# A change to a kernel

A Trainium2 kernel in raw Bass. Each change is traced through the code before it is run; then its result is given, and at the end why.

## The inputs

From the reference program:

~~~python
D_MODEL = 1024
BATCH = 1
SEQ = 256
DEPTH = 2
N_MIXERS = 4
ALPHA = (2 * DEPTH) ** 0.25
BETA = (8 * DEPTH) ** -0.25
LN_EPS = 1e-5
ML_HEADS = 4
ML_DV = D_MODEL // ML_HEADS
ML_DK = ML_DV // 2
ML_CHUNK = 64
ML_IN = 2 * ML_HEADS * ML_DK + 2 * D_MODEL + 4 * ML_HEADS
GLA_HEADS = 4
GLA_DK = D_MODEL // 2 // GLA_HEADS
GLA_DV = D_MODEL // GLA_HEADS
GLA_RANK = 16
GLA_TAU = 16.0
GLA_CHUNK = 32
GLA_IN = 2 * GLA_HEADS * GLA_DK + 2 * D_MODEL + 2 * GLA_RANK
LRU_WIDTH = D_MODEL
LRU_BLOCKS = 4
LRU_BW = LRU_WIDTH // LRU_BLOCKS
CONV_WIDTH = 4
LRU_C = 8.0
LRU_IN = 2 * LRU_WIDTH
MLA_HEADS = 8
MLA_NOPE = 128
MLA_ROPE = 64
MLA_DV = 128
MLA_Q_RANK = 384
MLA_KV_RANK = 256
MLA_IN = MLA_Q_RANK + MLA_KV_RANK + MLA_ROPE
ROPE_THETA = 10000.0
Q_BLOCK = 128
N_EXPERTS = 16
EXPERT_FF = 1024
CAPACITY_FACTOR = 2
N_MLSTM = (DEPTH - 0 + N_MIXERS - 1) // N_MIXERS
N_GLA = (DEPTH - 1 + N_MIXERS - 1) // N_MIXERS
N_LRU = (DEPTH - 2 + N_MIXERS - 1) // N_MIXERS
HEAD_DIM = 64
def setup_inputs(seed=0):
    out = dict(first_inputs(seed))
    for name, value in second_inputs(seed + 1).items():
        if name != "x":
            out[name + "_2"] = value
    for name, value in third_inputs(seed + 2).items():
        if name != "x":
            out[name + "_3"] = value
    return out
def setup_inputs(seed=0):
    import zlib
    import numpy as np
    out = dict(_drawn_inputs(seed))
    spreads = {}
    factors = {'mlstm_norm_g': 3.41,
     'gla_norm_g': 3.893,
     'l0_norm_g_2': 4.005,
     'l0_nsa_gate_b_2': 5.298,
     'l0_cmp_pe_k_2': 8.0,
     'mem_norm_g_2': 8.0,
     'pool_scale_3': 2.822,
     'c_w_in_3': 5.794,
     'c_w_out_3': 5.714,
     'rel_bias_3': 8.0,
     'final_norm_3': 2.789}
    for name, (base, spread) in spreads.items():
        noise = np.random.default_rng([zlib.crc32(name.encode()), seed]).standard_normal(out[name].shape)
        drawn = base * np.exp(spread * noise) if base else spread * noise
        out[name] = jnp.asarray(drawn.astype(out[name].dtype))
    for name, factor in factors.items():
        out[name] = (out[name] * factor).astype(out[name].dtype)
    return out
~~~

## The kernel

This version passes the check below. Parts that the changes do not touch are left out, as marked.

~~~python
import math
from contextlib import ExitStack, contextmanager
import numpy as np
import concourse.bass as bass
from concourse import mybir
F32 = mybir.dt.float32
F32R = mybir.dt.float32r
I32 = mybir.dt.int32
ALU = mybir.AluOpType
ACT = mybir.ActivationFunctionType
AX = mybir.AxisListType.X
P = 128
T = 256
TT = T // P
D = 1024
DC = D // P
BANK = 512
SLOTS = 6
SLOT = 4096
NEG = -1e30
# ... lines 21 to 26 left out
E, CAP, FF = 16, 2 * T // 16, 1024
QUADS = E * CAP // P
EQ = P // CAP
HD = 64
# ... lines 31 to 34 left out
CONV_K = 31
# ... lines 36 to 63 left out
    own = np.where(p[None, :] <= p[:, None], 0.0, NEG)
# ... lines 65 to 83 left out
    bucket = np.where(dist < 16, dist, np.minimum(large, 31))
# ... lines 85 to 90 left out
        self.consts = consts
        self.layout, cols = const_layout()
# ... lines 93 to 105 left out
        self.work = self.place("work", [P, WORK])
# ... lines 107 to 111 left out
        self.small = self.place("small", [P, 640])
        self.small_i = self.place("small_integers", [P, 2], I32)
        self.keep = self.work[:, 4608:5120]
        self.ps = ctx.enter_context(nc.psum_tensor("accumulators", [P, 8, BANK], F32))
# ... lines 116 to 130 left out
        self.bias_stored = ctx.enter_context(nc.semaphore("bias_stored"))
# ... lines 132 to 188 left out
            def _(pool):
                pool.sem_clear(range(other[0].num, other[-1].num + 1))
            yield block, {n: mine[i] for i, n in enumerate(names)}
class Stream:
    def __init__(self, m, units, full, depth, first, group, parts, split=0, raw=None, shape=None):
# ... lines 194 to 196 left out
        self.ready_made = AHEAD if split else 0
# ... lines 198 to 216 left out
        for dst, src in self.parts(g, j, self.slot(j)):
            sp.dma_start(dst, src).then_inc(self.m.slot_loaded[self.slots[j % self.depth]], 16)
    def prefetch(self, sp, hold=None):
# ... lines 220 to 225 left out
    def load_rest(self, sp, after=None):
# ... lines 227 to 255 left out
    def quarter(self, k, low, width=BANK):
        return self.shape(self.m.quarters[:, (self.q0 + k) % 4, low, :], width)
# ... lines 258 to 263 left out
        high, raw = self.quarter(k, 0, width), self.raw(self.slot(j), k, width)
# ... lines 265 to 272 left out
        low, raw, high = self.quarter(k, 1, width), self.raw(self.slot(j), k, width), self.quarter(k, 0, width).bitcast(F32)
# ... lines 274 to 293 left out
    def next(self):
        q = self.m.queue
        i = q.index(self)
        return q[i + 1] if i + 1 < len(q) else None
class Order:
    def __init__(self, start, stop, c=None, given=None, made=None):
        self.start, self.stop, self.c, self.given, self.made = start, stop, c, given, made
# ... lines 301 to 360 left out
def transposed(m, n, src, dst, gain=None, low=None):
# ... lines 362 to 400 left out
def project(m, stream, n, lhs, z, early=None, late=None, rows=False):
# ... lines 402 to 420 left out
            def _(pool):
                row_steps(m, pool, s["row_steps"], norms, m.norm_rows[1])
# ... lines 423 to 467 left out
def follow(m, stream, sp):
    nxt = stream.next()
    if nxt:
        nxt.prefetch(sp, lambda: stream.wait_quarters(sp, stream.quarters))
class RmsTail:
    def __init__(self, m, scratch, gain=None, final=None, rows=None, out=None, eps=1e-6):
        self.m, self.gain, self.final, self.rows, self.out, self.eps = m, gain, final, rows, out, eps
        self.diagonal = [scratch[:, t * P:(t + 1) * P] for t in range(TT)]
        self.sums = m.small[:, 0:8].rearrange("p (r t h) -> p r t h", r=2, t=TT)
        self.rstd = m.small[:, 8:12].rearrange("p (r t) -> p r t", r=2)
        self.warm = m.small[:, 12:13]
# ... lines 479 to 514 left out
        def high(t, c):
            act.wait_ge(s["turned"], (DC * t + c) // 2 + 1)
            act.activation(self.m.xT_r[:, 0, c, t * P:(t + 1) * P], self.turn(t, c), ACT.Copy,
                           scale=gain[:, c:c + 1]).then_inc(s["high_moved"], 1)
# ... lines 519 to 577 left out
        def low(t, c):
            dve.wait_ge(s["high_moved"], (DC * t + c) // 2 * 2 + 2)
            dve.scalar_tensor_tensor(self.m.xT_r[:, 1, c, t * P:(t + 1) * P], self.turn(t, c), gain[:, c:c + 1],
                                     self.m.xT_r[:, 0, c, t * P:(t + 1) * P].bitcast(F32), ALU.mult, ALU.subtract).then_inc(s["low_moved"], 1)
# ... lines 582 to 613 left out
    def __init__(self, m, layer, i, norm, banks, into, scratch=None, eps=1e-5):
        self.m, self.norm, self.banks, self.into, self.eps = m, norm, banks, into, eps
        self.rows = m.norm_rows[i]
# ... lines 617 to 744 left out
def out_matmuls(m, stream, pe, s, chunks, lhs, bank, hidden=None):
# ... lines 746 to 770 left out
        tail.bank = 4
        @block.sync
        def _(sp):
            stream.load_rest(sp)
            tail.sync(sp, s)
            follow(m, stream, sp)
        @block.tensor
        def _(pe):
            out_matmuls(m, stream, pe, s, chunks, lhs, 0)
            tail.tensor(pe, s)
        @block.scalar
        def _(act):
            for i in range(stream.ready_made, chunks):
                stream.high_part(act, i // 8, i // 4 % 2, i % 4)
            stream.high_ahead(act)
            tail.warm_root(act, s)
            tail.scalar(act, s)
        @block.vector
        def _(dve):
            for i in range(stream.ready_made, chunks):
                stream.low_part(dve, i // 8, i // 4 % 2, i % 4, last=(i == chunks - 1))
            stream.low_ahead(dve)
            tail.vector(dve, s, lambda t, h: m.ps[:, 2 * t + h, :], 1.0, lambda eng: stream.wait_quarters(eng, chunks))
def lhs_x(m):
    return lambda part, c, t: m.xT_r[:, part, c, t * P:(t + 1) * P]
# ... lines 796 to 806 left out
MLSTM_UNITS = ((3072, 16), (0, 512), (512, 512), (1024, 512), (1536, 512), (2048, 512), (2560, 512))
def mlstm(m, in_stream, out_stream, gate_b, tail):
    GATES, Q, K, V, O = 0, 1, 2, 3, 5
    H, ar, w = ML_HEADS, m.arena, m.work
    ar_r, w_r = m.arena_r, m.work_r
    q, keys = ([ar_r[:, a + 1024 * p:a + 1024 * p + 1024].rearrange("p (h t) -> p h t", h=H) for p in range(2)] for a in (0, 2048))
# ... lines 813 to 822 left out
    rows = w[0:H, 4096:4096 + 4 * T].rearrange("p (d k t) -> p d k t", d=2, k=2)
# ... lines 824 to 834 left out
    spread = m.ps[:, 5, :].rearrange("p (d t) -> p d t", d=2)
# ... lines 836 to 842 left out
    def high(h, c):
        return m.work_r[:, (2 * h + c) * T:(2 * h + c + 1) * T]
    def low(h, c):
        return m.work_r[:, (DC + 2 * h + c) * T:(DC + 2 * h + c + 1) * T]
    proj = Projection(m, in_stream, ("gates", "split_turned", "split_turned", "head_rows", "head_rows", "row_sigmoid", "row_sigmoid"),
                      {GATES: (G, gb), Q: q, K: keys, V: v_parts[0], V + 1: v_parts[1], O: o[0], O + 1: o[1]}, width={GATES: NG})
    n, tiles = len(MLSTM_UNITS), -(-m.column_count // P)
# ... lines 850 to 857 left out
        def _(sp):
            sp.dma_start(gb, gate_b.rearrange("a b (h o) -> (a b h) o", o=1)).then_inc(s["bias_loaded"], 16)
            sp.dma_start(m.cst[:, P:], m.consts[:, P:m.cst.shape[1]]).then_inc(m.constants_loaded, 16)
            in_stream.load_rest(sp, {2: m.load_columns})
            follow(m, in_stream, sp)
# ... lines 863 to 1053 left out
                dve.tensor_scalar(rstd[h], mv[h].rearrange("p (t k) -> p t k", t=TT)[:, :, 1], 1e-5, None, ALU.add).then_inc(s["eps_added"], 1)
# ... lines 1055 to 1139 left out
        def _(act):
            for t, a, b, n in pieces:
                act.activation(z[:, t, b:b + n], z[:, t, b:b + n], func).then_inc(s["gate_ready"], 1)
        @block.vector
        def _(dve):
            for i, (t, a, b, n) in enumerate(pieces):
                dve.wait_ge(s["gate_ready"], i + 1)
                dve.tensor_tensor(z[:, t, a:a + n], z[:, t, a:a + n], z[:, t, b:b + n], ALU.mult).then_inc(s["steps"], 1)
def mixed_out(m, stream, z, chunks, tail, gains=None, low=None):
# ... lines 1149 to 1152 left out
    high = lambda c: m.work_r[:, c * T:(c + 1) * T]
    if low is None:
        low = lambda c: m.work_r[:, (n + c) * T:(n + c + 1) * T]
    transposed(m, n, lambda c, t: z[:, t, chunks[c]:chunks[c] + P], high, gain, low)
    project_out(m, stream, n, lambda part, c, t: (high, low)[part](c)[:, t * P:(t + 1) * P], tail)
def moe(m, stream, layer, tail, under=None):
    ar = m.arena
# ... lines 1160 to 1186 left out
    HALF = DC // 2
# ... lines 1188 to 1190 left out
    with m.stage("moe", "max_ready", "exp_ready", "steps", "aff_ready", "aff_turned", "pos_ready", "pos_turned", "sel_ready", "selg_ready",
# ... lines 1192 to 1194 left out
        def _(sp):
# ... lines 1196 to 1204 left out
            if stream.next():
# ... lines 1206 to 1211 stand in the diff
            def gather(q):
                pe.wait_ge(s["sel_ready"], 1 if q == 0 else 2)
                if q > 0:
                    pe.wait_ge(s["xin_vector"], HALF * q)
                    pe.wait_ge(s["xin_scalar"], HALF * q)
# ... lines 1217 to 1300 left out
            def xin_half(q):
                act.wait_ge(s["gathered"], 2 * q + 2)
                for c in range(HALF, DC):
                    act.activation(xin[:, c, q * P:(q + 1) * P], gathered_at(c), ACT.Identity, scale=g[:, c:c + 1],
                                   bias=b[:, c:c + 1]).then_inc(s["xin_scalar"], 1)
# ... lines 1306 to 1328 left out
        def _(dve):
            link = chain(dve, s["steps"])
            def xin_half(q):
                dve.wait_ge(s["gathered"], 2 * q + 1)
                for c in range(HALF):
                    dve.tensor_scalar(xin[:, c, q * P:(q + 1) * P], gathered_at(c), g[:, c:c + 1], b[:, c:c + 1], ALU.mult,
                                      ALU.add).then_inc(s["xin_vector"], 1)
# ... lines 1336 to 1358 left out
            link(dve.tensor_copy(pos, m.ps[:, 0, 0:2 * E].rearrange("p (t e) -> p t e", t=TT)))
# ... lines 1360 to 1369 stand in the diff
            dve.wait_ge(s["scatter_turned"], 1)
            dve.tensor_copy(scatter[:, 0:2].rearrange("p q t -> p (q t)"), m.ps[:, 6, :]).then_inc(s["scatter_moved"], 1)
            xin_half(2)
# ... lines 1373 to 1375 left out
            for q in range(QUADS):
                if q == 1:
                    dve.wait_ge(s["row_steps"], 2 * TT)
                if q > 0:
                    for t in range(TT):
                        for h in range(2):
# ... lines 1382 to 1387 stand in the diff
                dve.wait_ge(s["hidden_turned"], q + 1)
                dve.tensor_copy(hT.rearrange("p c n -> p (c n)"), turn).then_inc(s["hT_ready"], 1)
                if under and q == 0:
                    under.moved(dve, s)
                stream.wait_used(dve, q, DOWN)
                dve.tensor_copy(out[:, BANK:2 * BANK], down[:, BANK:2 * BANK]).then_inc(s["vector_half"], 1)
# ... lines 1394 to 1396 left out
def gla(m, in_stream, out_stream, gate_w, tail):
    LOW, Q, K, V, Z = 0, 1, 2, 3, 5
    H, DK, DV, R = 4, P, 2 * P, GLA_RANK
    ar, w = m.arena, m.work
    q, keys = (ar[:, a:a + 1024].rearrange("p (h t) -> p h t", h=H) for a in (0, 1024))
# ... lines 1402 to 1414 left out
    gain, bias = m.columns["gla_norm_g"], m.columns["gla_gate_b"]
# ... lines 1416 to 1424 left out
    def high(h, c):
        return m.work_r[:, (2 * h + c) * T:(2 * h + c + 1) * T]
    def low(h, c):
        return m.work_r[:, (DC + 2 * h + c) * T:(DC + 2 * h + c + 1) * T]
    out = m.ps[:, 7, :].rearrange("p (t n) -> p t n", t=TT)
    proj = Projection(m, in_stream, ("low_rank", "turned", "turned", "plain", "plain", "row_silu", "row_silu"),
                      {LOW: lowT, Q: q, K: keys, V: v[0], V + 1: v[1], Z: z[0], Z + 1: z[1]}, width={LOW: NL})
# ... lines 1432 to 1439 left out
    with m.stage("gla", *proj.names, "gate_w_loaded", "gate_w_scaled", "bias_ready", "gates_made", "sizes", "exp_out", "ln_out", "steps", "sums_ready",
# ... lines 1441 to 1443 left out
        def _(sp):
            for d in range(2):
                sp.dma_start(gw[of_way[d], :], gate_w[d]).then_inc(s["gate_w_loaded"], 16)
            in_stream.load_rest(sp)
            follow(m, in_stream, sp)
# ... lines 1449 to 1589 left out
        def _(dve):
# ... lines 1591 to 1626 left out
                dve.tensor_scalar(rstd[h], mv[h].rearrange("p (t k) -> p t k", t=TT)[:, :, 1], 1e-5, None, ALU.add).then_inc(s["eps_added"], 1)
# ... lines 1628 to 1641 left out
            def between(u, k):
# ... lines 1643 to 1662 left out
                if at == (6, 3):
# ... lines 1664 to 1674 stand in the diff
                added(dve.tensor_tensor(m.x[:, t, :], m.x[:, t, :], rows[:, 0, :], ALU.mult))
# ... lines 1676 to 1690 left out
def rms_turned(m, src, gain, rows, eps=1e-6):
# ... lines 1692 to 1739 left out
ROUND = 1.5 * 2.0 ** 23
# ... lines 1741 to 1751 stand in the diff
        self.late, self.early = w[:, 1024:2048], w[:, 5120:6144]
        self.kept = m.arena[:, 12288:13312]
        self.sin, self.cos, self.k, self.pos = (w[:, x:y] for x, y in ((0, 512), (512, 1024), (1024, 1536), (1536, 1792)))
        self.pos_i = m.place("positions", [P, T], I32, m.at["work"] + 4 * 2048)
        self.attn = [m.arena[:, 11520 + T * i:11520 + T * (i + 1)] for i in range(2)]
# ... lines 1757 to 1761 left out
    def sync(self, sp, s, q, j):
        if (q, j) == (0, 8):
# ... lines 1764 to 1769 stand in the diff
            else:
                at = 24 * (1 + (p - 2) // 4) + self.STEPS[(p - 2) % 4] + SLOTS
            if 24 * q + j == at:
# ... lines 1773 to 1780 stand in the diff
                pe.wait_ge(s["gate_done"], 1)
# ... lines 1782 to 1789 left out
        if j == 0 and q > 1:
            pe.wait_ge(s["kept"], q - 1)
# ... lines 1792 to 1806 left out
    def scalar(self, act, s, q):
# ... lines 1808 to 1822 left out
        if q == 3:
            act.wait_ge(s["hidden_turned"], QUADS)
            act.activation(self.attn[0], self.cos[:, 0:T], ACT.Sin).then_inc(s["tables_made"], 1)
            act.activation(self.attn[1], self.sin[:, 0:T], ACT.Sin, scale=m.const("freq")[:, 2:3]).then_inc(s["tables_made"], 1)
            act.wait_ge(s["kept"], 2)
            act.copy(self.kept, self.late).then_inc(s["passed_on"], 1)
# ... lines 1829 to 1836 left out
    def moved(self, dve, s):
# ... lines 1838 to 1843 stand in the diff
        dve.wait_ge(s["positions_loaded"], 16)
# ... lines 1845 to 1854 left out
        link(dve.tensor_tensor(cos, cos, k, ALU.add))
        for x in (cos, sin):
# ... lines 1857 to 1863 stand in the diff
        self.m, self.stream, self.kinds, self.places = m, stream, kinds, places
        self.widths, self.orders, self.cos, self.sin, self.tmp, self.half = width or {}, orders or {}, cos, sin, tmp, half
        self.scalar_count = [sum((k in self.SCALAR) + (k == "half_silu") for k in kinds[:u + 1]) for u in range(len(kinds))]
        self.vector_count = [sum(k in self.VECTOR for k in kinds[:u + 1]) for u in range(len(kinds))]
        self.swap_count = [sum(k == "swapped" for k in kinds[:u + 1]) for u in range(len(kinds))]
        self.rotated_count = [sum(k in ("swapped", "paired") for k in kinds[:u + 1]) for u in range(len(kinds))]
# ... lines 1870 to 1875 left out
    def quarter(self, pe, s, u, k):
        m, stream = self.m, self.stream
# ... lines 1878 to 1882 left out
        kind = self.kinds[u]
# ... lines 1884 to 1889 left out
        def plain(t, out, a, n, alone=True):
# ... lines 1891 to 1895 left out
        if kind in ("plain", "row_silu", "row_sigmoid", "head_rows"):
# ... lines 1897 to 1903 left out
        elif kind in ("gates", "low_rank"):
# ... lines 1905 to 1923 left out
    def high(self, act, u, k):
        self.stream.high_part(act, u // 2, u % 2, k, self.width(u), self.orders.get(u))
    def low(self, dve, u, k):
        self.stream.low_part(dve, u // 2, u % 2, k, self.width(u), order=self.orders.get(u))
    def high_later(self, act, i):
        n, nxt = 4 * len(self.kinds), self.stream.next()
        if i < n:
            self.high(act, i // 4, i % 4)
        elif i < n + nxt.ready_made:
            nxt.high_part(act, 0, 0, i - n)
    def low_later(self, dve, i):
        n, nxt = 4 * len(self.kinds), self.stream.next()
        if i < n:
            self.low(dve, i // 4, i % 4)
        elif i < n + nxt.ready_made:
            nxt.low_part(dve, 0, 0, i - n)
    def leave_scalar(self, act, s, u):
        kind, z = self.kinds[u], self.places[u]
        if kind in ("paired", "gates"):
# ... lines 1943 to 1945 left out
        flat = banks.rearrange("p b n -> p (b n)")
        if kind == "swapped":
            act.copy(z.rearrange("p i t -> p (i t)"), flat).then_inc(s["raw"], 1)
        elif kind == "split_turned":
            act.copy(z[0].rearrange("p i t -> p (i t)"), flat).then_inc(s["scalar_freed"], 1)
# ... lines 1951 to 1954 left out
        elif kind == "turned":
            act.copy(z.rearrange("p i t -> p (i t)"), flat).then_inc(s["scalar_freed"], 1)
        elif kind == "index":
            act.copy(z[0], banks[:, 0, 0:T]).then_inc(s["scalar_freed"], 1)
        elif kind == "plain":
# ... lines 1960 to 1965 stand in the diff
            act.activation(z.rearrange("p t n -> p (t n)"), flat, ACT.Silu if kind == "row_silu" else ACT.Sigmoid).then_inc(s["scalar_freed"], 1)
# ... lines 1967 to 1969 left out
    def leave_vector(self, dve, s, u, link):
        kind, z, banks = self.kinds[u], self.places[u], self.banks(u)
# ... lines 1972 to 2016 left out
    def __init__(self, q, k, v, rows, gate, high, low, causal=True, out=((6, 384), (7, 384)), own=None, compressed=None):
        self.q, self.k, self.v, self.rows, self.gate, self.high, self.low = q, k, v, rows, gate, high, low
        self.causal, self.out, self.own, self.compressed = causal, out, own, compressed
# ... lines 2020 to 2030 left out
    def __init__(self, m, units, L, PT, compressed_scores=None, compressed_turned=None, scale=HD ** -0.5):
        self.m, self.units, self.L, self.PT, self.scale = m, units, L, PT, scale
        self.flat, self.ct = compressed_scores, compressed_turned
# ... lines 2034 to 2151 left out
        rows = self.out_rows(u)
        (bank, col), (other, _) = u.out
# ... lines 2154 to 2163 left out
    def high(self, act, s, i):
        u = self.units[i]
        rows = self.out_rows(u)
        act.wait_ge(s["gated"], i + 1)
        act.copy(u.high[rows], u.gate[rows]).then_inc(s["high"], 1)
    def low(self, dve, s, i):
        u = self.units[i]
        rows = self.out_rows(u)
        dve.wait_ge(s["high"], i + 1)
        dve.tensor_tensor(u.low[rows], u.gate[rows], u.high[rows].bitcast(F32), ALU.subtract).then_inc(s["low"], 1)
# ... lines 2174 to 2176 left out
def load_compressor(m, a, sp):
    w1, w2, pe_rows, gate_bias = compressor_places(m)
    for k, kind in enumerate(("k", "v")):
        rows = slice(k * HD, (k + 1) * HD)
        sp.dma_start(w1[rows], a[f"l0_cmp_w1_{kind}_2"].rearrange("l d e -> d l e")).then_inc(m.compressor_loaded, 16)
        sp.dma_start(w2[rows], a[f"l0_cmp_w2_{kind}_2"]).then_inc(m.compressor_loaded, 16)
        sp.dma_start(pe_rows[:, rows], a[f"l0_cmp_pe_{kind}_2"]).then_inc(m.compressor_loaded, 16)
    sp.dma_start(gate_bias, a["l0_nsa_gate_b_2"].partition_broadcast(P)).then_inc(m.compressor_loaded, 16)
EVEN_UNITS = [[(512, 256), (768, 128), (1024, 128)], [(0, 256), (256, 128), (384, 128)], [(896, 128), (1152, 128), (1280, 24)],
              [(1304, 256), (1560, 128), (1688, 128)], [(2328, 256), (2584, 128), (2712, 128)], [(1816, 256), (2072, 128), (2200, 128)],
# ... lines 2187 to 2193 stand in the diff
    zT_r = m.arena_r[:, 0:7168].rearrange("p (u i t) -> p u i t", u=7, i=4)
    home = {NK: 0, NQ: 1, NZ: 2, MK: 3, MQ: 4, MZ: 5, EQ_EZ: 6}
    places = {u: zT[:, i] for u, i in home.items()}
    mv = places[MV] = ar[:, 7168:8192].rearrange("p (t n) -> p t n", t=TT)
    nv = places[NV] = ar[:, 8192:8752].rearrange("p (t n) -> p t n", t=TT)
    proj = Projection(m, in_stream, ("swapped", "swapped", "plain", "silu", "swapped", "swapped", "plain", "silu", "half_silu"), places,
                      width={NV: 280}, cos=cos, sin=sin, tmp=m.cst[:, 512:1024].rearrange("p (i t) -> p i t", i=2), half=((NK, 0),),
                      orders={NK: EVEN_KEYS, NQ: [Order(0, 2 * T, c, "g i", "i g") for c in range(2)]})
# ... lines 2202 to 2204 left out
    constant, hidden, keys = m.small[:, 74:75], m.small[:, 76:106], m.small[:, 108:123]
# ... lines 2206 to 2209 left out
    own = gates.rearrange("p t (k h) -> p k t h", k=3)
# ... lines 2211 to 2214 left out
        g, i, rows = h // 4, h % 4, slice(h % 2 * HD, h % 2 * HD + HD)
# ... lines 2216 to 2219 left out
    both = [slice(0, HD), slice(HD, P)]
# ... lines 2221 to 2230 left out
    with m.stage("even", *proj.names, *heads.names, "pe_turned", "pe_moved", "hidden", "constant_ready", "hidden_ready", "made", "keys_ready",
                 "biased", "gates_ready") as (block, s):
        @block.sync
# ... lines 2234 to 2239 stand in the diff
            def compress(k):
# ... lines 2241 to 2392 left out
    both = [slice(0, HD), slice(HD, P)]
# ... lines 2394 to 2396 left out
def odd_layer(m, in_stream, out_stream, a, kvm, cos, sin):
    H = RET_HEADS
    ar, w = m.arena, m.work
# ... lines 2400 to 2402 left out
    kinds = ["paired", "paired", "plain", "plain", "row_silu", "row_silu", "half_silu", "paired", "paired", "plain", "plain", "row_silu", "row_silu"]
# ... lines 2404 to 2407 left out
    places = {u: rows(u) if k in ("plain", "row_silu") else blocks(u) for u, k in enumerate(kinds)}
    proj = Projection(m, in_stream, kinds, places, cos=cos, sin=sin, tmp=w[:, 0:1024].rearrange("p (i t) -> p i t", i=4))
# ... lines 2410 to 2424 left out
        def _(sp):
            a0 = m.layout["decay"][0]
            sp.dma_start(decay.rearrange("p h n -> p (h n)"), m.consts[:, a0:a0 + H * 2 * P]).then_inc(s["decay_loaded"], 16)
            in_stream.load_rest(sp)
            follow(m, in_stream, sp)
# ... lines 2430 to 2581 left out
    project_out(m, out_stream, len(chunks), lambda part, c, t: chunks[c][part][:, t * P:(t + 1) * P],
                RmsTail(m, w[:, 0:256], "ffn1_norm_0", a["final_norm_g_2"], w[:, 5120:6144]))
# ... lines 2584 to 2590 stand in the diff
    gate = m.work[:, 0:2 * BANK].rearrange("p (j f t) -> p j f t", j=2, f=2)
    up = m.work[:, 2 * BANK:3 * BANK].rearrange("p (f t) -> p f t", f=2)
# ... lines 2593 to 2602 left out
    with m.stage("ffn", "gate_freed", "up_freed", "gate_cross", "up_cross", "silu_out", "hidden_steps", *tail.names) as (block, s):
# ... lines 2604 to 2665 left out
        def _(dve):
# ... lines 2667 to 2693 left out
            for i in range(FFC):
                ds.low_part(dve, i // 8, i // 4 % 2, i % 4, last=(i == FFC - 1))
                if i < 4:
# ... lines 2697 to 2710 stand in the diff
    PAD = CONV_K - 1
    zp = ar[:, 9728:9728 + C * (T + PAD)].rearrange("p (c t) -> p c t", c=C)
    acc = ar[:, 10880:11904].rearrange("p (c t) -> p c t", c=C)
    tn = ar[:, 0:1024].rearrange("p (t n) -> p t n", t=TT)
    cw_rows = ar[0:CONV_K, 1024:1536]
    cw = m.small[:, 100:100 + C * 32].rearrange("p (c k) -> p c k", c=C)
    scale, cb, lg, lb = (m.columns[k] for k in ("pool_scale", "conv_b", "conv_ln_g", "conv_ln_b"))
    OFF = 16
    lv = [w[:, k * C * (T + OFF):(k + 1) * C * (T + OFF)].rearrange("p (c t) -> p c t", c=C) for k in range(5)]
# ... lines 2720 to 2729 stand in the diff
            sp.dma_start(pw, a["pool_w_3"][0].rearrange("g c d -> c g d")).then_inc(s["weights_loaded"], 16)
            sp.dma_start(cw_rows, a["conv_w_3"][0]).then_inc(s["weights_loaded"], 16)
        @block.gpsimd
        def _(pool):
            pool.memset(zp[:, :, 0:PAD], 0.0).then_inc(s["zeroed"], 1)
            for k in range(5):
                pool.memset(lv[k][:, :, 0:OFF], 0.0).then_inc(s["zeroed"], 1)
        @block.vector
        def _(dve):
            link = chain(dve, s["steps"])
            dve.wait_ge(s["zeroed"], 6)
# ... lines 2741 to 2747 stand in the diff
            for k in range(4):
                src, dst = lv[k][:, k if k else 0:, :], lv[k + 1][:, k if k else 0:, :]
                sh = 1 << k
                link(dve.tensor_tensor(dst[:, :, OFF:], src[:, :, OFF:], src[:, :, OFF - sh:OFF - sh + T], ALU.add))
            for g in range(C):
                sums = lv[g + 1][:, g, OFF:]
# ... lines 2754 to 2779 stand in the diff
            for c in range(C):
                last = pe.transpose(m.ps[:, 0, c * 32:c * 32 + CONV_K], cw_rows[:, c * P:(c + 1) * P], ident[0:CONV_K, 0:CONV_K])
# ... lines 2782 to 2800 stand in the diff
                                        tn[:, t, c * P:(c + 1) * P], ident)
# ... lines 2802 to 2808 stand in the diff
                    act.wait_ge(s["diagonal_used"], i - ND + 1)
                act.activation(diagonal[:, i % ND, :], ident, ACT.Copy, scale=cw[:, c, k:k + 1]).then_inc(s["diagonal_ready"], 1)
            act.wait_ge(s["eps_added"], 1)
            act.activation(rstd, rstd, ACT.Sqrt).then_inc(s["std_ready"], 1)
            act.wait_ge(s["back_turned"], 1)
            for c in range(C):
                act.activation(yT[:, C + c, :], m.ps[:, 6 + c // 2, (c % 2) * T:(c % 2 + 1) * T], ACT.Silu,
                               bias=lb[:, c:c + 1], scale=lg[:, c:c + 1]).then_inc(s["conv_out"], 1)
    yT_r = m.arena_r[:, 0:4096].rearrange("p (k c t) -> p k c t", k=2, c=DC)
    with m.stage("pool_conv_parts", "high_ready", "low_ready") as (block, s):
        @block.scalar
        def _(act):
            for c in range(0, DC, 2):
                act.copy(yT_r[:, 0, c:c + 2, :], yT[:, c:c + 2, :]).then_inc(s["high_ready"], 1)
        @block.vector
        def _(dve):
            for c in range(0, DC, 2):
                dve.wait_ge(s["high_ready"], c // 2 + 1)
                dve.tensor_tensor(yT_r[:, 1, c:c + 2, :], yT[:, c:c + 2, :], yT_r[:, 0, c:c + 2, :].bitcast(F32),
                                  ALU.subtract).then_inc(s["low_ready"], 1)
# ... lines 2829 to 2860 stand in the diff
        super().__init__(m, units, L, PT)
        self.bias, self.neg, self.tiles = bias, neg, tiles
    def load(self, sp, s, i):
        if i >= 2:
            sp.wait_ge(s["masked"], i - 1)
        loaded = s["bias0_loaded"] if i % 2 == 0 else s["bias1_loaded"]
        for b in range(2):
            for t in range(TT):
                sp.dma_start(self.bias[i % 2][:, b, self.units[i].span(t)], self.tiles[2 * i + b, t, :, 0:(t + 1) * P]).then_inc(loaded, 16)
# ... lines 2870 to 2883 left out
    def high(self, act, s, i):
        u = self.units[i]
        act.wait_ge(s["summed"], i + 1)
        act.copy(u.high.rearrange("p (t n) -> p t n", t=TT), self.sums_out(u)).then_inc(s["high"], 1)
    def low(self, dve, s, i):
        u = self.units[i]
        high, low = (x.rearrange("p (t n) -> p t n", t=TT) for x in (u.high, u.low))
        dve.wait_ge(s["high"], i + 1)
        dve.tensor_tensor(low, self.sums_out(u), high.bitcast(F32), ALU.subtract).then_inc(s["gated"], 1)
C_UNITS = [[(3072, 256), (3328, 128), (3456, 128)], [(3584, 64), (3584, 64), (3648, 8)]]
C_UNITS += [[(c, 256), (c + 256, 128), (c + 384, 128)] for c in (1024, 0, 2048, 1536, 512, 2560)]
def selected_attention(m, in_stream, out_stream, tiles, tail):
    QI, INDEX, K, Q, V = 0, 1, (2, 5), (3, 6), (4, 7)
# ... lines 2897 to 3081 left out
                heads.low(dve, s, i)
# ... lines 3083 to 3089 stand in the diff
        if layer == 0:
            pool_conv(m, next(q), next(q), a, tail)
# ... lines 3092 to 3114 left out
def streams(m, a):
# ... lines 3116 to 3125 left out
    for layer, (w_in, n, w_out) in enumerate((("ab_w_in_3", 1536, "ab_w_out_3"), ("c_w_in_3", 3656, "c_w_out_3"))):
# ... lines 3127 to 3133 stand in the diff
        ffn_stream(m, a["ffn2_w_gate_3"][layer], a["ffn2_w_up_3"][layer], 0)
        rows_stream(m, a["ffn2_w_down_3"][layer], D_FF, 2)
def begin(m, x):
# ... lines 3137 to 3144 left out
    with m.stage("begin", "first_rows", "last_rows", "ident_loaded", "turned", "high_moved", "low_moved") as (block, s):
        @block.sync
        def _(sp):
            sp.dma_start(m.x[:, 0, :], x[0, 0:P, :]).then_inc(s["first_rows"], 16)
            sp.dma_start(ident, m.consts[:, 0:P]).then_inc(s["ident_loaded"], 16)
            sp.dma_start(m.x[:, 1, :], x[0, P:T, :]).then_inc(s["last_rows"], 16)
            first.prefetch(sp)
# ... lines 3152 to 3172 left out
        def _(dve):
# ... lines 3174 to 3177 left out
            for k in range(first.ready_made):
                first.low_part(dve, 0, 0, k, first.first_width)
# ... lines 3180 to 3186 stand in the diff
        if layer == 0:
            mlstm(m, next(q), next(q), a["mlstm_gate_b"][0], tail)
# ... lines 3189 to 3202 left out
def kernel(**inputs):
# ... lines 3204 to 3215 left out
    consts = nc.dram_tensor("constants_dram", table.shape, F32, kind="ExternalInput").ap()
# ... lines 3217 to 3222 left out
~~~

## The check

Each version is built for the chip and then run in the instruction-level simulator with its race detector on. The run must end, and the outputs must be finite and agree with the reference within bounds. A version can fail by a data race, a semaphore race, a deadlock, NaN or inf, wrong values, a read of memory that it has not written, or a refusal by the build. The simulator fills memory that was never written with NaN and refuses most reads of bytes that still belong to an earlier tile.

## Change 1, to the kernel above

~~~diff
--- before.py
+++ after.py
@@ -1206,6 +1206,7 @@
                 stream.next().prefetch(sp)
         @block.gpsimd
         def _(pool):
+            pool.wait_ge(s["xin_vector"], HALF)
             row_steps(m, pool, s["row_steps"], norms, m.norm_rows[0])
         @block.tensor
         def _(pe):
@@ -1360,10 +1361,10 @@
             for t in range(TT):
                 chosen(t, 0, EQ)
             dve.sem_inc(s["sel_ready"], 1)
+            xin_half(0)
             for t in range(TT):
                 chosen(t, EQ, E)
             dve.sem_inc(s["sel_ready"], 1)
-            xin_half(0)
             for t in range(TT):
                 dve.tensor_tensor(selg[:, t], sel[:, t].bitcast(F32), bview(aff[:, t, :], 2, CAP), ALU.mult).then_inc(s["selg_ready"], 1)
             xin_half(1)
@@ -1382,6 +1383,8 @@
                             answer(q - 1, t, h).then_inc(s["added"], 1)
                 if under and q == 1:
                     under.angles(dve, s)
+                if under and q == QUADS - 1:
+                    under.lines(dve, s)
                 stream.wait_used(dve, q, UP)
                 dve.wait_ge(s["gate_done"], q + 1)
                 dve.tensor_tensor(hid, sg, up, ALU.mult).then_inc(s["hidden_ready"], 1)
@@ -1664,11 +1667,11 @@
                     rest(0)
                     rest(1)
             dve.tensor_scalar(low_bias, bias, -1.0 / GLA_TAU, None, ALU.mult).then_inc(s["bias_ready"], 1)
+            for k in range(in_stream.ready_made, 4):
+                proj.low(dve, 0, k)
             dve.wait_ge(s["gate_w_loaded"], 32)
             for d in range(2):
                 dve.tensor_scalar(gw[of_way[d], :], gw[of_way[d], :], 1.0 / GLA_TAU, None, ALU.mult).then_inc(s["gate_w_scaled"], 1)
-            for k in range(in_stream.ready_made, 4):
-                proj.low(dve, 0, k)
             rows, added = m.norm_rows[1], chain(dve, s["row_steps"])
             dve.wait_ge(m.norm_loaded, 32 * norms)
             for t in range(TT):
@@ -1741,11 +1744,14 @@
 HALF_TURN = 3.1415925
 class MemoryUnder:
     names = ("memory_loaded", "positions_loaded", "piece_loaded", "squares", "mean_ready", "root_ready", "scaled", "memory_turned", "memory_moved",
-             "piece_used", "products", "kept", "angles_ready", "angle_steps", "tables_made", "passed_on")
+             "piece_used", "products", "kept", "angles_ready", "angle_steps", "tables_made", "passed_on", "bias_loaded", "bias_spread", "bias_zeroed",
+             "bias_lines", "rows_stored")
     STEPS = (10, 14, 18, 22)
-    def __init__(self, m, a):
-        self.m, self.a = m, a
+    def __init__(self, m, a, rows, tiles):
+        self.m, self.a, self.rows, self.tiles = m, a, rows, tiles
         w = m.work
+        self.bias = m.small[0:32, 56:56 + HEADS]
+        self.line, self.bucket = w[0:HEADS, 3328:3840], w[0:32, 3840:4096]
         self.mem = w[:, 4096:6144].rearrange("p (t n) -> p t n", t=TT)
         self.pieces = m.place("memory_pieces", [P, 2, 2, BANK], F32, m.at["xT"] + 4 * DC * T)
         self.weights = [a[k].rearrange("(c p) n -> p c n", p=P) for k in ("l1_w_mem_kv_2", "l0_w_mem_kv_2")]
@@ -1764,6 +1770,14 @@
             sp.wait_ge(s["row_steps"], 2 * TT)
             sp.dma_start(self.mem, self.a["mem_2"][0].rearrange("(t p) n -> p t n", p=P)).then_inc(s["memory_loaded"], 16)
             sp.dma_start(self.pos_i[:, :], self.a["positions_2"][0].partition_broadcast(P)).then_inc(s["positions_loaded"], 16)
+        if (q, j) == (1, 0):
+            a0 = self.m.layout["dist_bucket"][0]
+            sp.dma_start(self.bias, self.a["rel_bias_3"]).then_inc(s["bias_loaded"], 16)
+            sp.dma_start(self.bucket, self.m.consts[0:32, a0:a0 + T]).then_inc(s["bias_loaded"], 16)
+        if (q, j) == (QUADS - 1, 3 * DC - 1):
+            sp.wait_ge(s["bias_lines"], 1)
+            sp.dma_start(self.rows, self.line).then_inc(s["rows_stored"], 16)
+            sp.wait_ge(s["rows_stored"], 16)
         for p in range(8):
             if p < 2:
                 at = 18
@@ -1773,8 +1787,16 @@
                 if p >= 2:
                     sp.wait_ge(s["piece_used"], p - 1)
                 sp.dma_start(self.pieces[:, p % 2], self.weights[p // 4][:, 2 * (p % 4):2 * (p % 4) + 2, :]).then_inc(s["piece_loaded"], 16)
+    def store_tiles(self, sp):
+        for t in range(TT):
+            src = bass.AP(self.rows.tensor, T - 1 - t * P, [[2 * T, HEADS], [-1, P], [1, T]])
+            sp.dma_start(self.tiles[:, t], src).then_inc(self.m.bias_stored, 16)
     def tensor(self, pe, s, q, j):
         m, memT = self.m, self.m.xT
+        if (q, j) == (QUADS - 1, 10):
+            pe.wait_ge(s["bias_loaded"], 32)
+            pe.wait_ge(s["gate_done"], QUADS)
+            pe.matmul(m.ps[0:HEADS, 0, 0:T], self.bias, self.bucket, start=True, stop=True).then_inc(s["bias_spread"], 1)
         if q == 0 and j in (18, 20):
             if j == 18:
                 pe.wait_ge(s["scaled"], TT)
@@ -1838,6 +1860,11 @@
         for c in range(DC):
             dve.wait_ge(s["memory_turned"], c // 4 + 1)
             dve.tensor_scalar(self.m.xT[:, c, :], self.half(c), self.gain[:, c:c + 1], None, ALU.mult).then_inc(s["memory_moved"], 1)
+    def lines(self, dve, s):
+        dve.memset(self.line[:, T:], 0.0).then_inc(s["bias_zeroed"], 1)
+        dve.wait_ge(s["bias_spread"], 1)
+        dve.wait_ge(s["bias_zeroed"], 1)
+        dve.tensor_copy(self.line[:, 0:T], self.m.ps[0:HEADS, 0, 0:T]).then_inc(s["bias_lines"], 1)
     def angles(self, dve, s):
         freq, pos, sin, cos, k = self.m.const("freq"), self.pos, self.sin, self.cos, self.k
         link = chain(dve, s["angle_steps"], 1)
@@ -1857,7 +1884,7 @@
             link(dve.tensor_scalar(x, x, -HALF_TURN, HALF_TURN, ALU.max, ALU.min))
         dve.sem_inc(s["angles_ready"], 1)
 class Projection:
-    SCALAR = ("plain", "keys", "silu", "turned", "half_silu", "row_silu", "row_sigmoid", "index", "split_turned", "head_rows", "low_rank")
+    SCALAR = ("plain", "keys", "silu", "turned", "half_silu", "row_silu", "row_sigmoid", "sigmoid", "index", "split_turned", "head_rows", "low_rank")
     VECTOR = ("plain", "keys", "swapped", "paired", "index", "gates", "split_turned", "head_rows")
     names = ("scalar_freed", "vector_freed", "raw", "swapped", "rotated", "rotary_steps")
     def __init__(self, m, stream, kinds, places, width=None, orders=None, cos=None, sin=None, tmp=None, half=()):
@@ -1960,6 +1987,8 @@
             act.copy(z[:, 0, :], banks[:, 0, 0:self.width(u)]).then_inc(s["scalar_freed"], 1)
         elif kind == "keys":
             act.copy(z[:, 0:2, :].rearrange("p i t -> p (i t)"), banks[:, 0, :]).then_inc(s["scalar_freed"], 1)
+        elif kind == "sigmoid":
+            act.activation(z.rearrange("p i t -> p (i t)"), flat, ACT.Sigmoid).then_inc(s["scalar_freed"], 1)
         elif kind == "silu":
             act.activation(z.rearrange("p i t -> p (i t)"), flat, ACT.Silu).then_inc(s["scalar_freed"], 1)
         elif kind in ("row_silu", "row_sigmoid"):
@@ -2187,7 +2216,7 @@
               [(2840, 256), (3096, 128), (3224, 128)], [(3352, 256), (3608, 128), (3736, 128)], [(3864, 256), (4120, 128), (4248, 128)]]
 EVEN_KEYS = (Order(0, T, 0, "k g", "g k"), Order(0, T, 1, "k g", "g k"), Order(T, 2 * T))
 ODD_UNITS = [[(c, 512)] for c in (0, 1024, 2048, 2560, 4096, 4608, 6144, 512, 1536, 3072, 3584, 5120, 5632)]
-def even_layer(m, in_stream, out_stream, a, kvm, cos, sin):
+def even_layer(m, in_stream, out_stream, a, kvm, cos, sin, tiles_stored):
     NK, NQ, NV, NZ, MK, MQ, MV, MZ, EQ_EZ = range(9)
     ar, w = m.arena, m.work
     zT = ar[:, 0:7168].rearrange("p (u i t) -> p u i t", u=7, i=4)
@@ -2234,6 +2263,7 @@
         def _(sp):
             load_compressor(m, a, sp)
             in_stream.load_rest(sp)
+            tiles_stored(sp)
             follow(m, in_stream, sp)
         @block.tensor
         def _(pe):
@@ -2584,7 +2614,7 @@
 def second_block(m, q, a, under):
     kvm = [x.rearrange("p (i t) -> p i t", i=4) for x in (under.kept, under.early)]
     rms_turned(m, m.x, "l0_norm_g", m.norm_rows[1])
-    even_layer(m, next(q), next(q), a, kvm[0], *under.attn)
+    even_layer(m, next(q), next(q), a, kvm[0], *under.attn, under.store_tiles)
     odd_layer(m, next(q), next(q), a, kvm[1], *under.ret)
 def ffn(m, gu_stream, down_stream, tail):
     hT = m.arena_r[:, 0:2 * FFC * T].rearrange("p (k c t) -> p k c t", k=2, c=FFC)
@@ -2697,14 +2727,41 @@
                     after(i, *end)
             ds.low_ahead(dve)
             tail.vector(dve, s, lambda t, h: m.ps[:, bank + 2 * t + h, :], 0.5, lambda eng: ds.wait_quarters(eng, FFC))
+def turned_columns(m, stream, kinds, places):
+    proj = Projection(m, stream, kinds, places)
+    n = len(kinds)
+    with m.stage("turned_columns", *proj.names) as (block, s):
+        @block.sync
+        def _(sp):
+            stream.load_rest(sp)
+            follow(m, stream, sp)
+        @block.tensor
+        def _(pe):
+            for u in range(n):
+                for k in range(4):
+                    proj.quarter(pe, s, u, k)
+        @block.scalar
+        def _(act):
+            for k in range(stream.ready_made, 4):
+                proj.high(act, 0, k)
+            for u in range(n):
+                for k in range(4):
+                    proj.high_later(act, 4 * u + k + 4)
+                    if k == 0 and u > 0:
+                        proj.leave_scalar(act, s, u - 1)
+            proj.leave_scalar(act, s, n - 1)
+        @block.vector
+        def _(dve):
+            for k in range(stream.ready_made, 4):
+                proj.low(dve, 0, k)
+            for i in range(4, 4 * n + 4):
+                proj.low_later(dve, i)
 def pool_conv(m, in_stream, out_stream, a, tail):
     NIN = 3 * BANK
     C = 4
     ar, w = m.arena, m.work
-    z = ar[:, 0:2 * NIN].rearrange("p (t n) -> p t n", t=TT)
-    project(m, in_stream, NIN, lhs_x(m), z)
     uT = ar[:, 3072:6144].rearrange("p (c t) -> p c t", c=12)
-    transposed(m, 12, lambda c, t: z[:, t, c * P:(c + 1) * P], lambda c: uT[:, c, :])
+    turned_columns(m, in_stream, ("turned", "turned", "sigmoid"), {u: uT[:, C * u:C * u + C, :] for u in range(NIN // BANK)})
     yT = ar[:, 6144:8192].rearrange("p (c t) -> p c t", c=DC)
     dm = ar[:, 8192:9216].rearrange("p (c t) -> p c t", c=C)
     pw = ar[:, 9216:9728].rearrange("p (c d) -> p c d", c=C)
@@ -2720,10 +2777,11 @@
     stats, mv, rstd = m.small[:, 80:92], m.small[:, 92:96], m.small[:, 96:98]
     ident = m.const("ident")
     first = m.const("pool_count").rearrange("p (g t) -> p g t", g=C)
-    VC, ND = 2, 8
-    turns = [(c, k) for c in range(VC, C) for k in range(CONV_K)]
+    VC, ND, SHARED = 2, 8, 16
+    turns = [(c, k) for c in range(VC, C) for k in range(CONV_K)] + [(VC - 1, k) for k in range(SHARED, CONV_K)]
+    own = [(c, k) for k in range(CONV_K) for c in range(VC) if c < VC - 1 or k < SHARED]
     diagonal = ar[:, 11904:11904 + ND * P].rearrange("p (i n) -> p i n", i=ND)
-    with m.stage("pool_conv", "weights_loaded", "cw_turned", "means_ready", "pooled", "sig_out", "conv_done", "acc_turned", "eps_added",
+    with m.stage("pool_conv", "weights_loaded", "cw_turned", "means_ready", "pooled", "conv_done", "acc_turned", "eps_added",
                  "std_ready", "normed", "back_turned", "pool_out", "conv_out", "steps", "taps", "cw_ready", "gated", "diagonal_ready", "diagonal_used", "zeroed") as (block, s):
         @block.sync
         def _(sp):
@@ -2741,7 +2799,6 @@
             dve.wait_ge(s["cw_turned"], 1)
             link(dve.tensor_copy(cw[:, :, 0:CONV_K], m.ps[:, 0, 0:C * 32].rearrange("p (c k) -> p c k", c=C)[:, :, 0:CONV_K]))
             dve.sem_inc(s["cw_ready"], 1)
-            dve.wait_ge(s["sig_out"], 1)
             link(dve.tensor_tensor(zp[:, :, PAD:], uT[:, C:2 * C, :], uT[:, 2 * C:3 * C, :], ALU.mult))
             dve.sem_inc(s["gated"], 1)
             link(dve.tensor_copy(lv[0][:, :, OFF:], uT[:, 0:C, :]))
@@ -2754,26 +2811,27 @@
                 link(dve.tensor_tensor(dm[:, g, 0:16], sums[:, 0:16], first[:, g, :], ALU.mult))
                 link(dve.tensor_scalar(dm[:, g, 16:], sums[:, 16:], 1.0 / (2 << g), None, ALU.mult))
             dve.tensor_tensor(dm, dm, uT[:, 0:C, :], ALU.subtract).then_inc(s["means_ready"], 1)
-            for k in range(CONV_K):
-                for c in range(VC):
-                    if k == 0:
-                        dve.tensor_scalar(acc[:, c, :], zp[:, c, 0:T], cw[:, c, 0:1], cb[:, c:c + 1], ALU.mult,
-                                          ALU.add).then_inc(s["taps"], 1)
-                    else:
-                        dve.wait_ge(s["taps"], (k - 1) * VC + c + 1)
-                        dve.scalar_tensor_tensor(acc[:, c, :], zp[:, c, k:k + T], cw[:, c, k:k + 1], acc[:, c, :],
-                                                 ALU.mult, ALU.add).then_inc(s["taps"], 1)
+            for i, (c, k) in enumerate(own):
+                if k == 0:
+                    dve.tensor_scalar(acc[:, c, :], zp[:, c, 0:T], cw[:, c, 0:1], cb[:, c:c + 1], ALU.mult, ALU.add).then_inc(s["taps"], 1)
+                else:
+                    dve.wait_ge(s["taps"], own.index((c, k - 1)) + 1)
+                    dve.scalar_tensor_tensor(acc[:, c, :], zp[:, c, k:k + T], cw[:, c, k:k + 1], acc[:, c, :],
+                                             ALU.mult, ALU.add).then_inc(s["taps"], 1)
+            dve.wait_ge(s["pooled"], 1)
+            for g in range(C):
+                dve.tensor_scalar(yT[:, g, :], m.ps[:, 6 + g // 2, (g % 2) * T:(g % 2 + 1) * T], scale[:, g:g + 1], None,
+                                  ALU.mult).then_inc(s["pool_out"], 1)
             for c in range(VC, C):
                 dve.wait_ge(s["diagonal_used"], (c - VC + 1) * CONV_K)
                 dve.tensor_scalar(acc[:, c, :], m.ps[:, c, 0:T], cb[:, c:c + 1], None, ALU.add).then_inc(s["taps"], 1)
+            dve.wait_ge(s["diagonal_used"], len(turns))
+            dve.wait_ge(s["taps"], len(own))
+            dve.tensor_tensor(acc[:, VC - 1, :], m.ps[:, VC - 1, 0:T], acc[:, VC - 1, :], ALU.add).then_inc(s["taps"], 1)
             added = [s["eps_added"], 0]
             dve.wait_ge(s["acc_turned"], 1)
             head_normed(dve, link, added, s["std_ready"], lambda t: m.ps[:, 4 + t, :], lambda t: tn[:, t, :], stats, mv, rstd, 1e-6)
             dve.sem_inc(s["normed"], 1)
-            dve.wait_ge(s["pooled"], 1)
-            for g in range(C):
-                dve.tensor_scalar(yT[:, g, :], m.ps[:, g // 2, (g % 2) * T:(g % 2 + 1) * T], scale[:, g:g + 1], None,
-                                  ALU.mult).then_inc(s["pool_out"], 1)
         @block.tensor
         def _(pe):
             pe.wait_ge(s["weights_loaded"], 32)
@@ -2782,19 +2840,21 @@
             last.then_inc(s["cw_turned"], 1)
             pe.wait_ge(s["gated"], 1)
             for i, (c, k) in enumerate(turns):
+                if (c, k) == (C - 1, 0):
+                    pe.wait_ge(s["means_ready"], 1)
+                    for g in range(C):
+                        last = pe.matmul(m.ps[:, 6 + g // 2, (g % 2) * T:(g % 2 + 1) * T], pw[:, g, :], dm[:, g, :], start=True, stop=True)
+                    last.then_inc(s["pooled"], 1)
                 pe.wait_ge(s["diagonal_ready"], i + 1)
-                pe.matmul(m.ps[:, c, 0:T], diagonal[:, i % ND, :], zp[:, c, k:k + T], start=(k == 0),
+                pe.matmul(m.ps[:, c, 0:T], diagonal[:, i % ND, :], zp[:, c, k:k + T], start=(k == (SHARED if c < VC else 0)),
                           stop=(k == CONV_K - 1)).then_inc(s["diagonal_used"], 1)
-            pe.wait_ge(s["means_ready"], 1)
-            for g in range(C):
-                last = pe.matmul(m.ps[:, g // 2, (g % 2) * T:(g % 2 + 1) * T], pw[:, g, :], dm[:, g, :], start=True, stop=True)
-            last.then_inc(s["pooled"], 1)
-            pe.wait_ge(s["taps"], CONV_K * VC + C - VC)
+            pe.wait_ge(s["taps"], len(own) + C - VC + 1)
             for t in range(TT):
                 for c in range(C):
                     last = pe.transpose(m.ps[:, 4 + t, c * P:(c + 1) * P], acc[:, c, t * P:(t + 1) * P], ident)
             last.then_inc(s["acc_turned"], 1)
             pe.wait_ge(s["normed"], 1)
+            pe.wait_ge(s["pool_out"], C)
             for c in range(C):
                 for t in range(TT):
                     last = pe.transpose(m.ps[:, 6 + c // 2, (c % 2) * T + t * P:(c % 2) * T + (t + 1) * P],
@@ -2802,7 +2862,6 @@
             last.then_inc(s["back_turned"], 1)
         @block.scalar
         def _(act):
-            act.activation(uT[:, 2 * C:3 * C, :], uT[:, 2 * C:3 * C, :], ACT.Sigmoid).then_inc(s["sig_out"], 1)
             act.wait_ge(s["cw_ready"], 1)
             for i, (c, k) in enumerate(turns):
                 if i >= ND:
@@ -2829,32 +2888,6 @@
     project_out(m, out_stream, DC, lambda part, c, t: yT_r[:, part, c, t * P:(t + 1) * P], tail)
 HEADS = 16
 IDX_HEADS, IDX_DIM = 8, 64
-def expand_bias(m, a, rows, tiles):
-    rb = m.small[0:32, 0:HEADS]
-    line = m.work[0:HEADS, 0:2 * T]
-    bucket = m.work[0:32, 1024:1024 + T]
-    with m.stage("expand_bias", "loaded", "spread", "ready", "stored", "zeroed") as (block, s):
-        @block.sync
-        def _(sp):
-            a0 = m.layout["dist_bucket"][0]
-            sp.dma_start(rb, a["rel_bias_3"]).then_inc(s["loaded"], 16)
-            sp.dma_start(bucket, m.consts[0:32, a0:a0 + T]).then_inc(s["loaded"], 16)
-            sp.wait_ge(s["ready"], 1)
-            sp.dma_start(rows, line).then_inc(s["stored"], 16)
-            sp.wait_ge(s["stored"], 16)
-            for t in range(TT):
-                src = bass.AP(rows.tensor, T - 1 - t * P, [[2 * T, HEADS], [-1, P], [1, T]])
-                sp.dma_start(tiles[:, t], src).then_inc(m.bias_stored, 16)
-        @block.tensor
-        def _(pe):
-            pe.wait_ge(s["loaded"], 32)
-            pe.matmul(m.ps[0:HEADS, 0, 0:T], rb, bucket, start=True, stop=True).then_inc(s["spread"], 1)
-        @block.vector
-        def _(dve):
-            dve.memset(line[:, T:], 0.0).then_inc(s["zeroed"], 1)
-            dve.wait_ge(s["spread"], 1)
-            dve.wait_ge(s["zeroed"], 1)
-            dve.tensor_copy(line[:, 0:T], m.ps[0:HEADS, 0, 0:T]).then_inc(s["ready"], 1)
 class SelectedHeads(Heads):
     names = Heads.names + ("bias0_loaded", "bias1_loaded")
     def __init__(self, m, units, L, PT, bias, neg, tiles):
@@ -3083,7 +3116,6 @@
     project_out(m, out_stream, len(units), lambda part, c, t: (units[c].high, units[c].low)[part][:, t * P:(t + 1) * P], tail)
 def third_block(m, q, a, rows, tiles, out):
     scratch = m.work[:, 4096:4352]
-    expand_bias(m, a, rows, tiles)
     for layer in range(DEPTH):
         ffn(m, next(q), next(q), RmsTail(m, scratch, f"mix_norm_{layer}"))
         tail = RmsTail(m, scratch, f"ffn2_norm_{layer}")
@@ -3127,7 +3159,7 @@
         ffn_stream(m, a["ffn1_w_gate_3"][layer], a["ffn1_w_up_3"][layer], 0)
         rows_stream(m, a["ffn1_w_down_3"][layer], D_FF, 2)
         if layer == 0:
-            columns_stream(m, a[w_in][0], n, 0)
+            units_stream(m, [[(a[w_in][0], c, BANK)] for c in range(0, n, BANK)], 0)
         else:
             units_stream(m, [[(a[w_in][0], c, n) for c, n in u] for u in C_UNITS], 0)
         rows_stream(m, a[w_out][0], D, 2)
@@ -3180,7 +3212,7 @@
 def layers(m, a, rows, tiles, out):
     q = iter(m.queue)
     banks = (4, 5, 6, 7), (0, 1, 2, 3)
-    under = MemoryUnder(m, a)
+    under = MemoryUnder(m, a, rows, tiles)
     for layer in range(DEPTH):
         norms = [(a["ln_g"][layer, i], a["ln_b"][layer, i]) for i in range(2)]
         tail = LnTail(m, layer, 0, norms[0] + (a["moe_router"][layer],), banks, "router")
~~~

### Trace

1. Hunks in order.
 - moe gpsimd: a wait on `xin_vector` ≥ `HALF` before `row_steps`.
 - moe vector: `xin_half(0)` moves before the second `chosen` loop; `under.lines` is added at q == QUADS-1.
 - gla vector: the `proj.low` loop moves above the `gate_w_loaded` wait.
 - `MemoryUnder`: five semaphores; `small[0:32, 56:72]`, work 3328:4096, PSUM bank 0, DRAM rows and tiles.
 - `Projection`: kind "sigmoid".
 - `even_layer`: `tiles_stored(sp)`.
 - `turned_columns` replaces `project` plus `transposed`.
 - `pool_conv`: taps shared with PE, pooled result in banks 6 and 7, `sig_out` gone.
 - `expand_bias` removed; layer 0 input becomes a `units_stream`.

2. moe start. HALF = 4 and QUADS = 16*32/128 = 4. Could the earlier `xin_half(0)` block? It waits `gathered` ≥ 1; `gather(0)` waits `sel_ready` ≥ 1, which is incremented just before. `gather(1)` wants `sel_ready` 2, `xin_vector` 4 and `xin_scalar` 4; DVE supplies 4 and then the second `sel_ready`. Pool waits for the same 4, with no dependence back on it before `row_steps` 2*TT at q = 1. No cycle. ScalarE could already write its half of `xin` during the second `chosen`; whether the DVE half shares bytes with a temporary is in left-out lines.

3. gla. `proj.low(dve, 0, k)` needs loaded slots and high parts, neither of which the printed lines tie to `gate_w_scaled`. The scaling still follows its own wait of 32. Only the order on DVE changes.

4. Bias inputs. At (1,0) SP issues two DMAs, each +16 on `bias_loaded`; PE waits 32, the full total, so both have landed. As the Trainium skill's DMA page says, only the full count means that data landed, and here nothing less is used. `bias` is [32,16] and `bucket` [32,256], both fp32 from partition 0. The output `ps[0:16, 0, 0:256]` is 1 KiB of one bank.

5. Does the bias matmul destroy an open group in bank 0? The PSUM page says a first matmul clears the bits of the bank and quadrant. At (3,10) PE first waits `gate_done` ≥ QUADS = 4, so ScalarE has finished the last gate. That wait makes sense where gate holds bank 0; the definitions of `gate` and `up` are left out. Any other holder of bank 0 at that point is not printed.

6. Does `lines` deadlock? DVE at q = 3 waits `bias_spread` 1 before it multiplies `hid`. PE needs `gate_done` 4 at j = 10, before the down part of 3*DC = 24 units, where `hidden_ready` would be needed. ScalarE's fourth gate needs gate matmuls and an earlier `hid`, both before `lines`. So PE passes j = 10 and DVE proceeds. The memset covers columns 256:512 and the copy 0:256; `bias_zeroed` is waited before the copy, so `bias_lines` covers both.

7. SP at (3,23) waits `bias_lines` 1, stores `line` to `rows`, waits 16. Is a unit that PE needs for (3,10) still unloaded then? Units up to (3,22) were issued, so no. `rows_stored` reaches 16 from one DMA, and the store finishes inside the stage.

8. `store_tiles` runs in `even_layer` on SP after that wait, with the old access pattern and 2 DMAs of 16 on `bias_stored`: 32, the same total as before, on a semaphore owned by `m`. The old stage had no wait of another engine that goes away except its own. `HEADS` is a module name defined before kernel execution, so its later textual position is harmless. `line` uses 3328:3840, `bucket` 3840:4096, `mem` begins at 4096, `pos_i` ends at 2304: no overlap among these. What else moe keeps in work 3328:4096 and `small` 56:72 is left out, as is the number of semaphores a stage offers.

9. `turned_columns`. Widths 512 at columns 0, 512, 1024; three units, 12 quarters, as 24 chunks of K gave before in the same split. ScalarE: quarters from `ready_made` to 3, then u = 0 makes 4..7; u = 1, k = 0 makes quarter 8 and leaves unit 0; u = 2 leaves unit 1 and makes the next stream's first quarters through `high_later(12..15)`; then unit 2 leaves. DVE's loop 4..15 matches. "sigmoid" is in SCALAR, so `scalar_count` is 1, 2, 3. The branch for "silu" is the same form; the final branch of `quarter` that should accept "sigmoid" is left out. Places: `uT[:, 0:4]`, `[4:8]`, `[8:12]`, each [P,4,256] contiguous, 1024 floats, equal to `flat`. Unit 2 is 1024..1535, the columns that the removed in-place Sigmoid covered. The stage's end replaces `sig_out` as the order for the gated product.

10. Conv split. `turns` = 31 + 31 + 15 = 77; `own` = 31 + 16 = 47. First: (0,0), (1,0) write acc with no read. Middle: (1,15) waits own.index((1,14))+1 = 30. Afterwards only channel 0: (0,16) is index 32 and waits own.index((0,15))+1 = 31. Last (0,30) waits 46. Each accumulator read has its predecessor complete.

11. PE: i = 0..30 in bank 2; at (3,0), i = 31, it waits `means_ready`, which DVE gives before its taps and without a PE wait after `gated`. It writes banks 6 and 7, then bank 3, then bank 1 with `start` at k = 16 and `stop` at 30. Bank 1 has no other use in this stage. ScalarE's ring of 8 waits `diagonal_used` i-7, running through 77.

12. DVE reads banks 6,7 after `pooled`, while PE writes banks 3 or 1: separate banks. It reads bank 2 after 31, bank 3 after 62, bank 1 after 77. Could `taps` ≥ 47 pass before (1,15) ended? The two added increments share the strict FIFO queue that the skill gives VectorE, and (0,30) waited on 46 taps, so (1,15) is done. Only one input of the final add is PSUM. Taps total 47 + 2 + 1 = 50, and PE waits `len(own) + C - VC + 1` = 50.

13. Back transposes overwrite banks 6,7. Does the pooled read still run? `pe.wait_ge(s["pool_out"], C)` closes it: 4 increments precede `normed` in DVE order.

14. Weighing. No fault is met in printed lines. The riskiest new access is the bias matmul into bank 0 in the middle of moe, closed by `pe.wait_ge(s["gate_done"], QUADS)` as far as printed. The residue is unseen occupancy of work 3328:4096 and `small` 56:72. The forecast is a pass.

Verdict before the run: it passes the check (chance of passing: 77 in 100).

### Result

The version passed the check. It also gave the right result on a Trainium2 chip.

## Why change 1 passed

A near version failed with a data race:

~~~text
PsumBankConflict: PSUM bank conflict (core 0): DVE READ(accumulators) and the earlier PE WRITE(accumulators) both use PSUM bank 1, partitions 0-31, and nothing orders them: the earlier instruction is PE instruction #7167 and engine DVE is only synchronized with PE instructions through #7163.
Prior Instruction I-13224 :  PE Matmult out=[dt.float32@accumulators_set+768:[[4096, 128], [1, 256]]] in=[dt.float32@arena_51_set+8960:[[13312, 128], [1, 256]], dt.float32@arena_51_set+9600:[[13312, 128], [1, 128]]] start_tensor_calc=True stop_tensor_calc=True tile_size=(128, 128) tile_position=(0, 0)  update:S[set0_3]++1
[cut]
~~~

From that version to this one:

~~~diff
--- before.py
+++ after.py
@@ -2819,4 +2819,8 @@
                     dve.scalar_tensor_tensor(acc[:, c, :], zp[:, c, k:k + T], cw[:, c, k:k + 1], acc[:, c, :],
                                              ALU.mult, ALU.add).then_inc(s["taps"], 1)
+            dve.wait_ge(s["pooled"], 1)
+            for g in range(C):
+                dve.tensor_scalar(yT[:, g, :], m.ps[:, 6 + g // 2, (g % 2) * T:(g % 2 + 1) * T], scale[:, g:g + 1], None,
+                                  ALU.mult).then_inc(s["pool_out"], 1)
             for c in range(VC, C):
                 dve.wait_ge(s["diagonal_used"], (c - VC + 1) * CONV_K)
@@ -2829,8 +2833,4 @@
             head_normed(dve, link, added, s["std_ready"], lambda t: m.ps[:, 4 + t, :], lambda t: tn[:, t, :], stats, mv, rstd, 1e-6)
             dve.sem_inc(s["normed"], 1)
-            dve.wait_ge(s["pooled"], 1)
-            for g in range(C):
-                dve.tensor_scalar(yT[:, g, :], m.ps[:, g // 2, (g % 2) * T:(g % 2 + 1) * T], scale[:, g:g + 1], None,
-                                  ALU.mult).then_inc(s["pool_out"], 1)
         @block.tensor
         def _(pe):
@@ -2841,11 +2841,12 @@
             pe.wait_ge(s["gated"], 1)
             for i, (c, k) in enumerate(turns):
+                if (c, k) == (C - 1, 0):
+                    pe.wait_ge(s["means_ready"], 1)
+                    for g in range(C):
+                        last = pe.matmul(m.ps[:, 6 + g // 2, (g % 2) * T:(g % 2 + 1) * T], pw[:, g, :], dm[:, g, :], start=True, stop=True)
+                    last.then_inc(s["pooled"], 1)
                 pe.wait_ge(s["diagonal_ready"], i + 1)
                 pe.matmul(m.ps[:, c, 0:T], diagonal[:, i % ND, :], zp[:, c, k:k + T], start=(k == (SHARED if c < VC else 0)),
                           stop=(k == CONV_K - 1)).then_inc(s["diagonal_used"], 1)
-            pe.wait_ge(s["means_ready"], 1)
-            for g in range(C):
-                last = pe.matmul(m.ps[:, g // 2, (g % 2) * T:(g % 2 + 1) * T], pw[:, g, :], dm[:, g, :], start=True, stop=True)
-            last.then_inc(s["pooled"], 1)
             pe.wait_ge(s["taps"], len(own) + C - VC + 1)
             for t in range(TT):
@@ -2854,4 +2855,5 @@
             last.then_inc(s["acc_turned"], 1)
             pe.wait_ge(s["normed"], 1)
+            pe.wait_ge(s["pool_out"], C)
             for c in range(C):
                 for t in range(TT):
~~~

The near version broke at PSUM bank 1. `acc[:, VC - 1, :]` is finished by a DVE add that reads `m.ps[:, VC - 1, 0:T]` after `diagonal_used` reaches 77.

In the near version PE went straight on to the four pooled matmuls after that last tap, into `m.ps[:, g // 2, ...]`, so g = 2 and 3 wrote bank 1. Their wait was `means_ready`, which does not cover the add.

The message fits. Output `accumulators_set+768` is 512 + 256, bank 1, g = 3. Inputs 8960 = 8192 + 3·256 (`dm`) and 9600 = 9216 + 3·128 (`pw`) agree. #7167 is four after #7163, so #7163 is likely the last tap. The DVE read is not named, but it can only be the add: the pooled read, the stage's other DVE read of bank 1, waits for `pooled`, which #7167 itself raises.

This version writes `m.ps[:, 6 + g // 2, ...]`, so within this stage bank 1 holds only the shared taps. The reads move to 6 and 7 too. The back transposes reuse those banks, and `pe.wait_ge(s["pool_out"], C)` orders them.

The rule is the message's, and the Trainium skill's PSUM page agrees: two engines on one bank and quadrant need an order, even at different columns. The near version on a chip: not run.

The trace in hindsight. Steps 11 and 12 decided it: bank 1 used for nothing else, and the counts 31, 62, 77 and 50. These recount correctly.

Step 2 is false in "no dependence back on it before `row_steps` 2*TT at q = 1": SP waits for `row_steps` 2*TT under `(q, j) == (0, 8)`. No cycle shows in the printed lines: the wait added on Pool is for `xin_vector`, which follows `gathered` and `sel_ready` and not that SP wait; the body of `row_steps` is left out.

Step 14 called the bank 0 bias matmul riskiest; the near run points to bank 1.

Steps 5 to 8 rested partly on left-out lines (bank 0 holders, the fourth gate's inputs, load order, occupancy of work and small). Step 9's "as 24 chunks of K gave before" and its `quarter` branch are unprinted as well. For this check, the pass settles these doubts about the new version.

To carry over. When a change puts a new accumulation into a PSUM bank, list every later write to that bank in the same stage and find the wait that orders it after the new result is read; a wait for the matmuls before the read does not hold back the matmuls that follow.
